# A change to a kernel

A Trainium2 kernel in Tile for eight cores. Each change is traced through the code before it is run; then its result is given, and at the end why.

## The inputs

From the reference program:

~~~python
D_MODEL = 1024
BATCH = 1
SEQ = 512
DEPTH = 2
HEAD_DIM = 64
HEADS_PER_GROUP = 4
GROUP_WIDTH = HEADS_PER_GROUP * HEAD_DIM
N_MIXERS = 4
D_MIX = N_MIXERS * GROUP_WIDTH
MLA_Q_RANK = 192
MLA_KV_RANK = 128
MLA_NOPE_DIM = HEAD_DIM
MLA_ROPE_DIM = 32
MLA_V_DIM = HEAD_DIM
ROPE_THETA = 10000.0
Q_BLOCK = 128
MOBA_BLOCK = 256
MOBA_TOPK = 3
MOBA_Q_CHUNK = 32
CONV_WIDTH = 31
NUM_BUCKETS = 32
MAX_DISTANCE = 1024
NORM_EPS = 1e-6
COLS_MLA = MLA_Q_RANK + MLA_KV_RANK + MLA_ROPE_DIM
COLS_SB = 3 * GROUP_WIDTH
COLS_MOBA = 3 * GROUP_WIDTH
COLS_CONV = 2 * GROUP_WIDTH
COLS_GATE = D_MIX
D_IN_PROJ = COLS_MLA + COLS_SB + COLS_MOBA + COLS_CONV + COLS_GATE
SPLITS = [COLS_MLA, COLS_MLA + COLS_SB, COLS_MLA + COLS_SB + COLS_MOBA,
          COLS_MLA + COLS_SB + COLS_MOBA + COLS_CONV]
kernel_name = "hymba_mla_stickbreak_moba_conformer"
_drawn_inputs = setup_float32
def setup_float32(seed: int = 0) -> dict:
    key = jax.random.key(0)
    ks = jax.random.split(key, 16)
    f32 = jnp.float32
    def nrm(k, shape, fan_in):
        return jax.random.normal(k, shape, f32) * (fan_in ** -0.5)
    def gain(k, shape):
        return 1.0 + 0.05 * jax.random.normal(k, shape, f32)
    return {
        "x": jax.random.normal(ks[0], (BATCH, SEQ, D_MODEL), f32),
        "pre_norm_g": gain(ks[1], (DEPTH, D_MODEL)),
        "w_in": nrm(ks[2], (DEPTH, D_MODEL, D_IN_PROJ), D_MODEL),
        "mla_q_norm_g": gain(ks[3], (DEPTH, MLA_Q_RANK)),
        "mla_w_uq": nrm(ks[4], (DEPTH, MLA_Q_RANK, HEADS_PER_GROUP * (MLA_NOPE_DIM + MLA_ROPE_DIM)), MLA_Q_RANK),
        "mla_kv_norm_g": gain(ks[5], (DEPTH, MLA_KV_RANK)),
        "mla_w_ukv": nrm(ks[6], (DEPTH, MLA_KV_RANK, HEADS_PER_GROUP * (MLA_NOPE_DIM + MLA_V_DIM)), MLA_KV_RANK),
        "rel_bias": 0.2 * jax.random.normal(ks[7], (NUM_BUCKETS, HEADS_PER_GROUP), f32),
        "conv_dw_w": nrm(ks[8], (DEPTH, CONV_WIDTH, GROUP_WIDTH), CONV_WIDTH),
        "conv_dw_b": 0.02 * jax.random.normal(ks[9], (DEPTH, GROUP_WIDTH), f32),
        "conv_ln_g": gain(ks[10], (DEPTH, GROUP_WIDTH)),
        "conv_ln_b": 0.02 * jax.random.normal(ks[11], (DEPTH, GROUP_WIDTH), f32),
        "conv_pw_w": nrm(ks[12], (DEPTH, GROUP_WIDTH, GROUP_WIDTH), GROUP_WIDTH),
        "conv_pw_b": 0.02 * jax.random.normal(ks[13], (DEPTH, GROUP_WIDTH), f32),
        "w_out": nrm(ks[14], (DEPTH, D_MIX, D_MODEL), D_MIX),
        "post_norm_g": gain(ks[15], (DEPTH, D_MODEL)),
    }
def setup_float32(seed=0):
    import zlib
    import numpy as np
    out = dict(_drawn_inputs(seed))
    spreads = {}
    factors = {'mla_q_norm_g': 6.989,
     'mla_kv_norm_g': 3.938,
     'conv_ln_b': 3.807,
     'conv_dw_b': 2.779,
     'conv_pw_b': 3.793}
    for name, (base, spread) in spreads.items():
        noise = np.random.default_rng([zlib.crc32(name.encode()), seed]).standard_normal(out[name].shape)
        drawn = base * np.exp(spread * noise) if base else spread * noise
        out[name] = __import__('jax').numpy.asarray(drawn.astype(out[name].dtype))
    for name, factor in factors.items():
        out[name] = (out[name] * factor).astype(out[name].dtype)
    return out
def setup_inputs():
    return {k: jnp.asarray(v).astype(jnp.bfloat16) for k, v in setup_float32(0).items()}
~~~

## The kernel

This version passes the check below.

~~~python
import contextlib
import math
import types
import numpy as np
import concourse.bass as bass
from concourse import mybir
BF = mybir.dt.bfloat16
F32 = mybir.dt.float32
F32R = mybir.dt.float32r
ACT = mybir.ActivationFunctionType
OP = mybir.AluOpType
AX = mybir.AxisListType
GROUPS = [list(range(8))]
EPS = 1e-6
NEG = -30000.0
ORDERS = ((
    "hq cast K kT Q CV qT SM kmr cem ce zcm KN VM km UQ xg nmb zc XS G vml x4 r12 qm TAP Pb qmr gem MS sp "
    "cvs ge CT V csrc nma tc Db Pa bst CUM vsm crs Da MT cn AT PTbA PTbD ST sg aT PVO cv2 PTaA oas2 "
    "PVS csem GC oas1 cse PTaD to gecm PVM gec sT obs PW tm OP1 sgc yc OP2 ym OP3 "
), (
    "hq CV Q cem ce K qT xg XS kmr kT VM x4 UQ SM vml qm r12 KN nmb TAP km G cvs qmr Pb zcm CT Db zc "
    "MS csrc gem tc V nma bst Pa sp vsm crs ge cn MT Da ST CUM PTbD cv2 PTbA AT csem aT sg PVO PTaD "
    "PTaA oas2 PVS cse oas1 PVM obs to sT tm PW OP1 yc ym OP2 OP3 "
))
BUCKET_STARTS = [1, 2, 3, 4, 5, 6, 7, 8, 9, 10, 11, 12, 13, 14, 15, 16,
                 21, 27, 35, 46, 59, 77, 99, 128, 166, 216, 280, 363, 470]
def input_shard_spec():
    return {"x": (None, ("core_a", "core_b", "hbm"), None)}
def bf16_array(a):
    import ml_dtypes
    return np.asarray(a, np.float32).astype(ml_dtypes.bfloat16)
def constants():
    p = np.arange(128)
    ident = np.eye(128)
    anti = np.eye(128)[::-1]
    neg_tri = -(p[:, None] >= p[None, :]).astype(np.float32)
    neg_one = -np.ones((128, 128))
    pair = ((p[:, None] % 64) == (p[None, :] % 64)).astype(np.float32) / 1024.0
    per_half = []
    for hf in range(2):
        row = 64 * (p // 32) + p % 32 + 32 * hf
        sb = np.concatenate(
            [np.where(128 * kb + p[:, None] < row[None, :], 0.0, NEG) for kb in range(2)], 1)
        k = np.arange(256)
        ml = np.where(k[None, :] <= row[:, None], 0.0, NEG)
        per_half.append(np.concatenate([anti, neg_tri, neg_one, sb, ml], 1))
    cb = bf16_array(np.stack(per_half))
    freqs = (10000.0 ** (-np.arange(16, dtype=np.float32) / 16)).astype(np.float32)
    ang = np.arange(512, dtype=np.float32)[:, None] * freqs[None, :]
    cos, sin = np.cos(ang).astype(np.float32), np.sin(ang).astype(np.float32)
    cf = np.zeros((8, 128, 320), np.float32)
    scale = 96 ** -0.5
    for r in range(8):
        hf = r % 2
        c, s = cos[64 * r:64 * r + 64], sin[64 * r:64 * r + 64]
        cf[r, 64:96, 0:64] = np.concatenate([c, c], 1).T
        cf[r, 96:128, 0:64] = np.concatenate([-s, s], 1).T
        q = np.arange(256)
        row = 64 * (q // 32) + q % 32 + 32 * hf
        cf[r, 64:96, 64:320] = np.concatenate([cos[row], cos[row]], 1).T * scale
        cf[r, 96:128, 64:320] = np.concatenate([-sin[row], sin[row]], 1).T * scale
    d = 511 - np.arange(1024)
    bucket = np.searchsorted(np.array(BUCKET_STARTS), np.maximum(d, 0), side="right")
    onehot = np.zeros((33, 1024), np.float32)
    for i in range(1024):
        onehot[bucket[i] if d[i] >= 0 else 32, i] = 1.0
    sel = np.zeros((128, 4, 9))
    for r in range(4):
        for g in range(8):
            if 4 * g + r <= 30:
                sel[30 - 4 * g - r, r, g] = 1.0
        sel[31, r, 8] = 1.0
    eye4 = (p[:, None] % 32 == np.arange(32)[None, :]).astype(np.float32)
    return cb, cf, bf16_array(onehot), bf16_array(
        np.concatenate([ident, pair, sel.reshape(128, 36), eye4], 1))
def kernel(tc, ins, outs):
    nc = tc.nc
    cb_np, cf_np, oh_np, ip_np = constants()
    cb_dram = nc.inline_tensor(cb_np, "const_bf")
    cf_dram = nc.inline_tensor(cf_np, "const_f32")
    ip_dram = nc.inline_tensor(ip_np, "const_ident")
    oh_dram = nc.inline_tensor(oh_np, "const_onehot")
    bvec = nc.dram_tensor("bias_vec", [4096], BF)
    spid = nc.sync.partition_id()
    sh, shf = spid // 2, spid % 2
    tpid = nc.tensor.partition_id()
    thf = tpid % 2
    ppid = nc.gpsimd.partition_id()
    phf = ppid % 2
    w_in, w_out = ins["w_in"], ins["w_out"]
    with tc.sbuf_pool(name="sb", bufs=1) as sb, \
            tc.psum_pool(name="ps", bufs=1) as pp, contextlib.ExitStack() as stack:
        def st(name, shape, dt=BF):
            return sb.tile(shape, dt, name=name)
        def tmp(name, shape, dt=BF):
            return sb.tile(shape, dt, name=name, tag=name)
        def bank(b, dt=F32):
            return pp.tile([128, 512 if dt == F32 else 1024], dt, name=f"bank{b}", tag=f"b{b}")
        def order(inst, after, sync=True):
            cls = mybir.DependencyClass.Sync if sync else mybir.DependencyClass.NoSync
            tc.add_manual_dep(inst.ins, after.ins.name,
                              mybir.DependencyInfo(cls, mybir.DependencyReason.DATA), reason="order")
        def load(out, in_, after=None, eng=None):
            d = (eng or nc.sync).dma_start(out=out, in_=in_)
            if after is not None:
                order(d, after)
            return d
        class InOrder:
            def __init__(self, eng):
                self.eng, self.last = eng, None
            def follow(self, inst):
                if self.last is not None:
                    order(inst, self.last, sync=False)
                self.last = inst
                return inst
            def __getattr__(self, name):
                call = getattr(self.eng, name)
                return lambda *a, **k: self.follow(call(*a, **k))
        pe, pool, vec, act = (InOrder(e) for e in (nc.tensor, nc.gpsimd, nc.vector, nc.scalar))
        xb = st("xb", [128, 512])
        for half in (1, 0):
            load(out=xb[64 * half:64 * half + 64, :], in_=ins["x"][0][:, 512 * half:512 * half + 512],
                 eng=nc.scalar if half else nc.sync)
        ip = st("ip", [128, 324])
        nc.sync.dma_start(out=ip[:], in_=ip_dram[:, :])
        ident, pair_b = ip[:, 0:128], ip[:, 128:256]
        cb_src = cb_dram[bass.ds(shf, 1)].rearrange("o p n -> (o p) n")
        cb = st("cb", [128, 896])
        anti = cb[:, 0:128]
        neg_tri, neg_one = cb[:, 128:256], cb[:, 256:384]
        sb_mask = cb[:, 384:640].rearrange("p (k q) -> p k q", k=2)
        ml_mask = cb[:, 640:896]
        cf = st("cf", [128, 320], F32)
        junkw = st("junkw", [128, 512])
        x4 = st("x4", [128, 544])
        epst = st("epst", [128, 1], F32)
        pool.memset(junkw[:], 0.0)
        pair = st("pair", [128, 128], F32)
        vec.tensor_copy(pair[:], pair_b)
        def warm(n):
            w = bank(7)
            for _ in range(n):
                pe.matmul(w[:], junkw[:, 0:128], junkw[:], start=True, stop=True)
        warm(5)
        gpre = st("gpre", [128, 2, 512])
        gpost = st("gpost", [128, 2, 512])
        def load_gain(t, src, l, after=None):
            for half in range(2):
                a = src[l:l + 1, 512 * half:512 * half + 512]
                load(out=t[64 * half:64 * half + 64, l], in_=bass.AP(
                    tensor=a.tensor, offset=a.offset, ap=[[0, 64], [1, 512]]), after=after,
                     eng=nc.sync if after or not half else nc.scalar)
        load_gain(gpre, ins["pre_norm_g"], 0)
        nc.scalar.preload_act_table_set("natural_log_exp_and_others")
        def load_gains(after):
            for half in range(2):
                a = ins["post_norm_g"][:, 512 * half:512 * half + 512]
                load(out=gpost[64 * half:64 * half + 64], in_=bass.AP(
                    tensor=a.tensor, offset=a.offset, ap=[[0, 64], [1024, 2], [1, 512]]), after=after)
            load_gain(gpre, ins["pre_norm_g"], 1, after)
        dwraw = st("dwraw", [32, 2, 32])
        oh = sb.tile([33, 1024], BF, name="oh", tag="yn")
        relb = st("relb", [33, 4])
        vec.memset(relb[32:33, :], NEG)
        wms = [st(f"wm{l}", [128, 8, 384]) for l in range(2)]
        wqkvs = [st(f"wqkv{l}", [128, 8, 3, 2, 64]) for l in range(2)]
        wcs = [st(f"wc{l}", [128, 8, 2, 32]) for l in range(2)]
        wghs = [st(f"wgh{l}", [128, 8, 3, 64]) for l in range(2)]
        wgcs = [st(f"wgc{l}", [128, 8, 256]) for l in range(2)]
        wos = [st(f"wo{l}", [128, 8, 1024]) for l in range(2)]
        def wi(l):
            return w_in[l].rearrange("(c p) n -> p c n", p=128)
        def load_wm(l, after=None):
            wm = wms[l]
            load(out=wm[:, :, 0:352], in_=wi(l)[:, :, 0:352], after=after)
        def swap_wm(l):
            wm = wms[l]
            pool.tensor_copy(wm[:, :, 352:368], wm[:, :, 336:352])
            pool.tensor_copy(wm[:, :, 368:384], wm[:, :, 320:336])
        def load_qkv(l, i, after=None):
            for m in range(2):
                d = load(out=wqkvs[l][:, :, i, m, :],
                         in_=wi(l)[:, :, bass.ds(352 + 768 * m + 256 * i + sh * 64, 64)], after=after)
            return d
        def load_wc(l, after=None):
            for i in range(2):
                d = load(out=wcs[l][:, :, i, :], in_=wi(l)[:, :, bass.ds(1888 + 256 * i + spid * 32, 32)],
                         after=after)
            return d
        def load_wg(l, after=None):
            for m in range(3):
                load(out=wghs[l][:, :, m], in_=wi(l)[:, :, bass.ds(2400 + 256 * m + sh * 64, 64)], after=after)
        def load_wgc(l, after=None):
            load(out=wgcs[l][:], in_=wi(l)[:, :, 3168:3424], after=after)
        def load_wo(l, after, parts=range(4)):
            for n in parts:
                if n < 2:
                    load(out=wos[l][64 * n:64 * n + 64, 0:4, :],
                         in_=w_out[l][256 * n + 256:256 * n + 512].rearrange("(h d) n -> d h n", d=64),
                         after=after)
                else:
                    c, row = ((6, 768), (4, 0))[n - 2]
                    load(out=wos[l][:, c:c + 2, :],
                         in_=w_out[l][row:row + 256].rearrange("(c p) n -> p c n", p=128), after=after)
        load_wm(0)
        load_qkv(0, 1)
        glat = st("glat", [128, 2, 3])
        load(out=glat[:, :, 0], in_=ins["mla_q_norm_g"][:, 0:128].rearrange("o p -> p o"), eng=nc.gpsimd)
        load(out=glat[0:64, :, 1], in_=ins["mla_q_norm_g"][:, 128:192].rearrange("o p -> p o"), eng=nc.gpsimd)
        load(out=glat[:, :, 2], in_=ins["mla_kv_norm_g"][:, :].rearrange("o p -> p o"), eng=nc.gpsimd)
        load(out=cf[:], in_=cf_dram[bass.ds(spid, 1)].rearrange("o p n -> (o p) n"))
        pool.memset(x4[:, 0:32], 0.0)
        pool.memset(epst[:], EPS)
        load(out=dwraw[0:31], in_=ins["conv_dw_w"][:, :, bass.ds(ppid * 32, 32)].rearrange("l t c -> t l c"),
             eng=nc.gpsimd)
        load(out=dwraw[31:32], eng=nc.gpsimd,
             in_=ins["conv_dw_b"][:, bass.ds(ppid * 32, 32)].rearrange("(o l) c -> o l c", o=1))
        load(out=relb[0:32, :], in_=ins["rel_bias"][:, :], eng=nc.gpsimd)
        load(out=oh[:], in_=oh_dram[:, :], eng=nc.gpsimd)
        uqa = st("uqa", [128, 2, 96])
        uqb = st("uqb", [64, 2, 96])
        uq = ins["mla_w_uq"]
        ukv = st("ukv", [128, 2, 128])
        bv = sb.tile([4, 1024], BF, name="bv", tag="ge")
        hank = st("hank", [128, 2, 512])
        lnp = st("lnp", [128, 2, 2, 2])
        lnpf = st("lnpf", [128, 2, 2, 2], F32)
        wpw = st("wpw", [128, 2, 2, 256])
        pwb = st("pwb", [128, 2, 2])
        def bias_table():
            for i in range(2):
                ps = bank(5 + 2 * i)
                pe.matmul(ps[0:4, :], relb[:], oh[:, 512 * i:512 * i + 512], start=True, stop=True)
                (vec.tensor_copy if i else act.copy)(bv[:, 512 * i:512 * i + 512], ps[0:4, :])
        def store_bias(after):
            d = load(out=bvec[:].rearrange("(h n) -> h n", h=4), in_=bv[:])
            order(d, after, sync=False)
        def load_hank():
            for pb in range(4):
                a = bvec[bass.ds(sh * 1024 + 32 + 64 * pb - 32 * shf, 1)]
                load(out=hank[32 * pb:32 * pb + 32], in_=bass.AP(
                    tensor=a.tensor, offset=a.offset, ap=[[1, 32], [256, 2], [1, 512]]))
        def load_mla(after):
            load(out=uqa[:], in_=uq[:, 0:128, bass.ds(sh * 96, 96)].rearrange("l r n -> r l n"), after=after)
            load(out=uqb[:], in_=uq[:, 128:192, bass.ds(sh * 96, 96)].rearrange("l r n -> r l n"), after=after)
            load(out=ukv[:], in_=ins["mla_w_ukv"][:, :, bass.ds(sh * 128, 128)].rearrange("l r n -> r l n"),
                 after=after)
        def load_small(after):
            small = [(lnp[:, n], src.rearrange("l (c p) -> p l c", p=128))
                     for n, src in enumerate((ins["conv_ln_g"], ins["conv_ln_b"]))]
            small.append((pwb[:], ins["conv_pw_b"].rearrange("l (c p) -> p l c", p=128)))
            small.append((wpw[:].rearrange("p l c n -> p (l c) n"),
                          ins["conv_pw_w"].rearrange("l (c p) n -> p (l c) n", p=128)))
            for out, in_ in small:
                load(out=out, in_=in_, after=after)
        ident_r = st("ident_r", [128, 128], F32R)
        vec.tensor_copy(ident_r[:], ident)
        ones = st("ones", [128, 128])
        vec.memset(ones[:], 1.0)
        ones15 = st("ones15", [128, 128])
        vec.memset(ones15[:], 1.5)
        wuqa = st("wuqa", [128, 2, 128], F32R)
        wuqb = st("wuqb", [64, 2, 128], F32R)
        wukv = st("wukv", [128, 2, 128], F32R)
        def cast_mla():
            for dst, src in ((wuqa, uqa), (wuqb, uqb)):
                pool.tensor_copy(dst[:, :, 0:96], src[:])
                pool.tensor_copy(dst[:, :, 96:112], src[:, :, 80:96])
                pool.tensor_copy(dst[:, :, 112:128], src[:, :, 64:80])
            pool.tensor_copy(wukv[:], ukv[:])
        dwts = [st(f"dwt{l}", [128, 9], F32) for l in range(2)]
        wdw = [st(f"wdw{l}", [128, 8, 32]) for l in range(2)]
        def taps_table():
            ps = bank(3)
            for l in range(2):
                for r in range(4):
                    pe.matmul(ps[32 * r:32 * r + 32, 9 * l:9 * l + 9], dwraw[:, l, :],
                              ip[0:32, 256 + 9 * r:265 + 9 * r], start=True, stop=True,
                              tile_position=(0, 32 * r))
            for l in range(2):
                vec.tensor_copy(dwts[l][:], ps[:, 9 * l:9 * l + 9])
            for l in range(2):
                pool.tensor_tensor(wdw[l][:], ip[:, 292:324].unsqueeze(1).to_broadcast([128, 8, 32]),
                                   dwts[l][:, 0:8].unsqueeze(2).to_broadcast([128, 8, 32]), OP.mult)
        def rsqrt(out, in_):
            act.activation(out, in_, ACT.Ln, bias=epst[0:out.shape[0], :])
            act.activation(out, out, ACT.Exp, scale=-0.5)
        def rstd_pair(name, ss):
            ps = bank(3)
            pe.matmul(ps[:, 0:1], pair[:], ss, start=True, stop=True)
            r = tmp(name, [128, 1], F32)
            rsqrt(r[:], ps[:, 0:1])
            return r
        def sum_squares(name, src):
            junk = tmp("sqjunk", [128, 512])
            ss = tmp(name, [128, 1], F32)
            act.activation(junk[:], src, ACT.Square, accum_out=ss[:])
            return ss
        hgs_all = [[st(f"hg{l}{i}", [128, 4, 8, 64]) for i in range(2)] for l in range(2)]
        lgs = [st(f"lg{l}", [128, 3, 8, 64], F32R) for l in range(2)]
        cgs = [st(f"cg{l}", [64, 8, 32]) for l in range(2)]
        obgs = [st(f"obg{l}", [64, 8, 32]) for l in range(2)]
        oags = [st(f"oag{l}", [128, 8, 32]) for l in range(2)]
        xalls = [st(f"xall{i}", [128, 8, 256]) for i in range(2)]
        every = hgs_all[0] + hgs_all[1] + lgs + cgs + obgs + oags + xalls
        evt = st("evt", [1, 16])
        cc = stack.enter_context(
            tc.collective(replica_groups=GROUPS, shared_outs=[t[:] for t in every], sems=14))
        slots = list(cc.sems)
        def broadcast(dst, src, pattern, how):
            recv = slots.pop(0)
            with tc.high_priority():
                inc = cc.remote_dma_broadcast_einops(dst, src, remote_sem=recv, **{how: pattern})
                pool.follow(cc.last_trigger)
                cc.wait_inc(recv, inc, acquire=[dst])
                e = pool.memset(evt[0:1, len(slots):len(slots) + 1], 0.0)
            return e
        stats = [st(f"stat{q}", [128, 4], F32) for q in range(2)]
        vec.memset(stats[1][:], 0.0)
        wrow = [4 * (k % 2) + k // 2 for k in range(8)]
        def mm(*a, **k):
            k["skip_group_check"] = True
            return pe.matmul(*a, **k)
        def sig_min(e, v):
            vec.tensor_scalar(e, v, -40.0, None, OP.max)
        def sig_act(e):
            act.activation(e, e, ACT.Exp, scale=-1.0)
            act.activation(e, e, ACT.Ln, bias=1.0)
            act.activation(e, e, ACT.Exp, scale=-1.0)
        def times(out, a, b):
            vec.tensor_tensor(out, a, b, OP.mult)
        xcur = xb[:]
        for l in range(2):
            wm, wqkv, wc, wgh, wgc, wo = wms[l], wqkvs[l], wcs[l], wghs[l], wgcs[l], wos[l]
            if l == 0:
                junk = tmp("yg", [128, 512], F32)
                act.activation(junk[:], xcur, ACT.Square, accum_out=stats[0][:, 3:4])
                rstd = rstd_pair("prs", stats[0][:, 3:4])
                warm(3)
            h = tmp("h", [128, 512], F32R)
            tps = (bank(2), bank(4))
            hgs = hgs_all[l]
            hts = []
            htl = tmp("htl", [128, 8, 64])
            halves = [slice(256 * i, 256 * i + 256) for i in range(2)]
            for cols in halves:
                vec.scalar_tensor_tensor(h[:, cols], xcur[:, cols], rstd[:], gpre[:, l, cols],
                                               OP.mult, OP.mult)
            for i, cols in enumerate(halves):
                for j in (2 * i, 2 * i + 1):
                    mm(tps[i][:, 128 * (j % 2):128 * (j % 2) + 128], h[:, 128 * j:128 * j + 128], ident_r[:],
                       start=True, stop=True)
                ht = st(f"ht{l}{i}", [128, 4, 64])
                (act.copy if i else vec.tensor_copy)(
                    ht[:].rearrange("p c r -> p (c r)"), tps[i][:, 0:256])
                e_h = broadcast(hgs[i][:], ht[:], "R p c a -> S p c R a", how="repeat")
                hts.append(ht)
            for i in range(2):
                vec.tensor_tensor(
                    htl[:, 4 * i:4 * i + 4].rearrange("p c r -> p (c r)"), tps[i][:, 0:256],
                    hts[i][:].rearrange("p c r -> p (c r)"), OP.subtract)
            def own(k):
                return hts[k // 4][:, k % 4, :]
            def full(k):
                return hgs[k // 4], k % 4
            if l == 0:
                swap_wm(0)
                warm(2)
            else:
                load_wg(1, e_h)
            sg, sgc = tmp("sg", [128, 384]), tmp("sgc", [128, 128])
            gec = tmp("gec", [128, 128], F32)
            def gate_mm(b):
                gcp = bank(b)
                for o in range(2):
                    for k in range(8):
                        mm(gcp[:, 64 * o:64 * o + 64], wgc[:, wrow[k], 128 * o:128 * o + 128], own(k),
                           start=k == 0, stop=k == 7)
                return gcp
            def gate_pre():
                sig_min(gec[:], gcp[:, 0:128])
                sig_act(gec[:])
                times(sgc[:], gcp[:, 0:128], gec[:])
            lat = bank(6)
            latv = lat[:, 0:192].rearrange("p (s r) -> p s r", s=3)
            pieces = ((0, 0, 0, 128), (2, 0, 192, 320), (1, 0, 128, 192), (1, 64, 320, 384))
            for n in range(2):
                for s, p0, c0, c1 in pieces:
                    p1 = p0 + c1 - c0
                    for k in range(8):
                        mm(latv[p0:p1, s, :], wm[:, wrow[k], c0:c1], htl[:, k, :] if n else own(k),
                           start=n == 0 and s == 0 and k == 0, stop=k == 7 and n == 1,
                           tile_position=(0, p0))
            lsq = tmp("lsq", [128, 3, 64])
            act.activation(lsq[:], latv, ACT.Square)
            if l:
                gcp = gate_mm(5)
            else:
                warm(1)
            lst = bank(4)
            mm(lst[:, 0:64], ones[:], lsq[:, 0, :], start=True, stop=False)
            mm(lst[:, 0:64], ones[0:64, :], lsq[0:64, 1, :], start=False, stop=True)
            mm(lst[:, 64:128], ones15[:], lsq[:, 2, :], start=True, stop=True)
            if l == 0:
                taps_table()
                bias_table()
                store_bias(e_h)
                load_qkv(0, 0, after=e_h)
                load_wc(0, after=e_h)
                load(out=cb[:], in_=cb_src[:, :], after=e_h)
                load_mla(e_h)
                load_hank()
            lrs = tmp("lrs", [128, 2, 64], F32)
            lts = st(f"lts{l}", [128, 3, 64], F32R)
            pool.memset(lts[96:128, 1, :].bitcast(F32), 0.0)
            k1 = tmp("k1", [96, 64], F32)
            k2 = tmp("k2", [96, 64], F32)
            vec.tensor_tensor(k1[64:96, :], latv[64:96, 1, :], cf[64:96, 0:64], OP.mult)
            vec.tensor_tensor(k2[64:96, :], latv[96:128, 1, :], cf[96:128, 0:64], OP.mult)
            vec.tensor_tensor(lts[64:96, 1, :], k1[64:96, :], k2[64:96, :], OP.add)
            act.activation(lrs[:].rearrange("p s r -> p (s r)"), lst[:, 0:128], ACT.Ln,
                                 bias=epst[:], scale=1.0 / 192)
            act.activation(lrs[:], lrs[:], ACT.Exp, scale=-0.5)
            for s, n, r in ((0, 128, 0), (1, 64, 0), (2, 128, 1)):
                vec.scalar_tensor_tensor(lts[0:n, s, :], latv[0:n, s, :], glat[0:n, l, s:s + 1],
                                               lrs[0:n, r, :], OP.mult, OP.mult)
            lg = lgs[l]
            e_l = broadcast(lg[:], lts[:], "R p s a -> S p s R a", how="repeat")
            if l == 0:
                load_wg(0, e_l)
                load_qkv(0, 2, after=e_l)
                load_small(e_l)
                load_wgc(0, after=e_l)
                load_wo(0, e_l, (0, 1))
            else:
                gate_pre()
                load_wo(1, e_l, (0, 1, 2))
            hq = tmp("hq", [128, 8, 256])
            def moba_mask(s, t):
                n = 512 if t else 256
                mm(s[:, 0:n], anti, hank[:, 1 - t, 0:n], start=False, stop=True)
            def mla_mask(s, t):
                mm(s[:, 256 * t:256 * t + 256], ident, ml_mask, start=False, stop=True)
            class Softmax:
                def __init__(self, tag):
                    self.tag = tag
                def maxes(self):
                    self.nm = tmp(f"nm{self.tag}", [128, 2], F32)
                    for t, s in enumerate(self.s):
                        vec.tensor_reduce(self.nm[:, t:t + 1], s, AX.X, OP.max, negate=True)
                def exps(self):
                    self.rs = tmp(f"rs{self.tag}", [128, 2], F32)
                    self.P = tmp(f"P{self.tag}", [128, 768])
                    for t, (s, lo, n) in enumerate(zip(self.s, (0, 256), (256, 512))):
                        act.activation(self.P[:, lo:lo + n], s, ACT.Exp,
                                       bias=self.nm[:, t:t + 1], accum_out=self.rs[:, t:t + 1])
                def norm(self):
                    vec.reciprocal(self.rs[:], self.rs[:])
                    self.D = tmp(f"D{self.tag}", [128, 2, 128])
                    vec.tensor_tensor(self.D[:], ident.unsqueeze(1).to_broadcast([128, 2, 128]),
                                      self.rs[:].unsqueeze(2).to_broadcast([128, 2, 128]), OP.mult)
                def transposes(self, banks):
                    P, D = self.P, self.D
                    self.pa, self.pb = bank(banks[0]), bank(banks[1])
                    for kb in range(2):
                        mm(self.pa[:, 256 * kb:256 * kb + 128], P[:, 128 * kb:128 * kb + 128], D[:, 0, :],
                           start=True, stop=True)
                        mm(self.pa[:, 256 * kb + 128:256 * kb + 256], P[:, 256 + 128 * kb:384 + 128 * kb],
                           D[:, 1, :], start=True, stop=True)
                    for kb in range(2, 4):
                        mm(self.pb[:, 128 * (kb - 2):128 * (kb - 1)], P[:, 256 + 128 * kb:384 + 128 * kb],
                           D[:, 1, :], start=True, stop=True)
                    self.PT = tmp(f"PT{self.tag}", [128, 768])
                def copy_a(self):
                    act.copy(self.PT[:, 0:512], self.pa[:])
                def copy_b(self):
                    vec.tensor_copy(self.PT[:, 512:768], self.pb[:, 0:256])
            def pv(b, v, PT):
                o = bank(b)
                for kb in range(4):
                    for t in range(2):
                        if kb < 2:
                            src = PT[:, 256 * kb + 128 * t:256 * kb + 128 * t + 128]
                        elif t:
                            src = PT[:, 256 + 128 * kb:384 + 128 * kb]
                        else:
                            continue
                        mm(o[64 * t:64 * t + 64, 0:128], v(kb), src, start=kb == 0,
                           stop=kb == (3 if t else 1), tile_position=(0, 64 * t))
                return o
            def gated(dst, o, m):
                for t in range(2):
                    times(dst[:, 4 * t:4 * t + 4].rearrange("p s a -> p (s a)"), o[64 * t:64 * t + 64, 0:128],
                          sg[64 * t:64 * t + 64, 128 * m:128 * m + 128])
            v = types.SimpleNamespace()
            moba, mla = Softmax("b"), Softmax("a")
            kT, qT = tmp("kT", [128, 512]), tmp("qT", [128, 256])
            ce, xg = tmp("ce", [128, 128], F32), tmp("xg", [128, 128])
            zns = (512, 256)
            zcs = [tmp(f"zc{i}", [128, n], F32) for i, n in enumerate(zns)]
            sps = [tmp(f"sp{i}", [128, n]) for i, n in enumerate(zns)]
            km, qm = tmp("km", [96, 512], F32R), tmp("qm", [96, 256], F32R)
            r1, r2 = tmp("r1", [96, 256], F32), tmp("r2", [96, 256], F32)
            vml, vsm = tmp("vml", [128, 4, 64]), tmp("vsm", [128, 4, 2, 64])
            cvs, aT = tmp("cvs", [128, 128]), tmp("aT", [128, 768])
            ge = tmp("gate", [128, 384], F32)
            bst, bag, crs = tmp("bst", [64, 6], F32), tmp("bag", [64, 2], F32), tmp("crs", [64, 1], F32)
            cn = tmp("cn", [64, 256])
            cv2, cse = tmp("cv2", [128, 2, 64], F32), tmp("cse", [128, 128], F32)
            cv2f = cv2[:].rearrange("p c r -> p (c r)")
            sT, yc, ym = (tmp(n, [128, 2, 64]) for n in ("sT", "yc", "ym"))
            csrc, oas, obs = (st(f"{n}{l}", [p, 8, 32]) for n, p in (("csrc", 64), ("oas", 128), ("obs", 64)))
            cg, oag, obg = cgs[l], oags[l], obgs[l]
            cgf = cg[:].rearrange("p r c -> p (r c)")
            ya = oag[:].rearrange("p (c f) a -> p c (f a)", c=4)
            chunks = [(ya[:, c, :], c) for c in range(4)] + [(yc[:, c, :], 6 + c) for c in range(2)] + \
                [(ym[:, c, :], 4 + c) for c in range(2)]
            def zreg(kb, t):
                if kb < 2:
                    return v.z[0][:, 256 * kb + 128 * t:256 * kb + 128 * t + 128]
                return v.z[1][:, 128 * (kb - 2):128 * (kb - 2) + 128]
            def spreg(kb, t):
                if kb < 2:
                    return sps[0][:, 256 * kb + 128 * t:256 * kb + 128 * t + 128]
                return sps[1][:, 128 * (kb - 2):128 * (kb - 2) + 128]
            class Step:
                def K():
                    v.kps = bank(2)
                    for k in range(8):
                        hg, kk = full(k)
                        mm(v.kps[:], wqkv[:, wrow[k], 1].rearrange("p m d -> p (m d)"), hg[:, kk],
                           start=k == 0, stop=k == 7)
                def kT():
                    act.copy(kT[:], v.kps[:])
                def Q():
                    v.qps = bank(3)
                    for k in range(8):
                        hg, kk = full(k)
                        mm(v.qps[:, 0:256], wqkv[:, wrow[k], 0].rearrange("p m d -> p (m d)"),
                           hg[:, kk, :, bass.ds(thf * 32, 32)], start=k == 0, stop=k == 7)
                def qT():
                    act.mul(qT[:], v.qps[:, 0:256], 0.125)
                def hq():
                    for i in range(2):
                        pool.tensor_copy(hq[:, 4 * i:4 * i + 4].rearrange("p c (r a) -> p c r a", r=8),
                                         hgs[i][:, :, :, bass.ds(phf * 32, 32)])
                def CV():
                    v.cp = bank(4)
                    for i in (1, 0):
                        for k in range(8):
                            hg, kk = full(k)
                            for j in range(4):
                                mm(v.cp[32 * j:32 * j + 32, 128 * i:128 * i + 128], wc[:, wrow[k], i, :],
                                   hg[:, kk, 2 * j:2 * j + 2, :], start=k == 0, stop=k == 7,
                                   tile_position=(0, 32 * j))
                def cem():
                    sig_min(ce[:], v.cp[:, 128:256])
                def ce():
                    sig_act(ce[:])
                def xg():
                    times(xg[:], v.cp[:, 0:128], ce[:])
                def SM():
                    v.z = (bank(0), bank(1))
                    moba.s = (bank(5)[:, 0:256], bank(6)[:])
                    def sb(kb):
                        ks = kT[0:64, 128 * kb:128 * kb + 128]
                        out, t0 = (v.z[0][:, 256 * kb:256 * kb + 256], 0) if kb < 2 else (zreg(kb, 1), 128)
                        mm(out, ks, qT[0:64, t0:256], start=kb in (0, 2), stop=False, tile_position=(0, 0))
                    def mo(t):
                        mm(moba.s[t], qT[64:128, 128 * t:128 * t + 128], kT[64:128, 0:256 + 256 * t],
                           start=True, stop=False, tile_position=(64, 0))
                    for fn, n in ((sb, 0), (mo, 1), (sb, 1), (sb, 2), (mo, 0), (sb, 3)):
                        fn(n)
                    for kb in range(4):
                        mm(zreg(kb, kb // 2), ident, sb_mask[:, kb % 2, :], start=False, stop=False)
                    for t in (1, 0):
                        n = 256 + 256 * t
                        mm(moba.s[t], anti, hank[:, 1 - t, 0:n], start=False, stop=True)
                def zcm():
                    for zc, z, n in zip(zcs, v.z, zns):
                        vec.tensor_scalar(zc[:], z[:, 0:n], 30.0, None, OP.min)
                def zc():
                    for zc in zcs:
                        act.activation(zc[:], zc[:], ACT.Exp)
                        act.activation(zc[:], zc[:], ACT.Ln, bias=1.0)
                def sp():
                    for sp, zc, z, n in zip(sps, zcs, v.z, zns):
                        vec.tensor_tensor(sp[:], z[:, 0:n], zc[:], OP.max)
                nmb, Pb, Db = moba.maxes, moba.exps, moba.norm
                def UQ():
                    v.ups = getattr(v, "ups", None) or bank(3)
                    mm(v.ups[:, 0:256], wuqa[:, l, :], lg[:, 0, :, bass.ds(thf * 32, 32)], start=True, stop=False)
                    mm(v.ups[:, 0:256], wuqb[:, l, :], lg[0:64, 1, :, bass.ds(thf * 32, 32)], start=False,
                       stop=True)
                def KN():
                    v.knp = bank(2)
                    mm(v.knp[:], wukv[:, l, :], lg[:, 2], start=True, stop=True)
                def VM():
                    v.ups = getattr(v, "ups", None) or bank(3)
                    for t in range(4):
                        mm(v.ups[:, 256 + 64 * t:320 + 64 * t],
                           lg[:, 2, 2 * t:2 * t + 2, :].rearrange("p r a -> p (r a)"),
                           wukv[:, l, 64:128], start=True, stop=True)
                def kmr():
                    pool.tensor_copy(km[64:96, :].rearrange("p (r a) -> p r a", r=8), lg[64:96, 1])
                def km():
                    act.copy(km[0:64, :], v.knp[0:64, :])
                def qm():
                    act.mul(qm[0:64, :], v.ups[0:64, 0:256], 96 ** -0.5)
                def r12():
                    vec.tensor_tensor(r1[64:96, :], v.ups[64:96, 0:256], cf[64:96, 64:320], OP.mult)
                    vec.tensor_tensor(r2[64:96, :], v.ups[96:128, 0:256], cf[96:128, 64:320], OP.mult)
                def qmr():
                    vec.tensor_tensor(qm[64:96, :], r1[64:96, :], r2[64:96, :], OP.add)
                def vml():
                    vec.tensor_copy(vml[:], v.ups[:, 256:512].rearrange("p (t d) -> p t d", t=4))
                def XS():
                    v.xs = bank(4)
                    mm(v.xs[:, 0:4], junkw[:, 0:128], junkw[:, 0:4], start=True, stop=False)
                    for j in range(4):
                        for r in range(4):
                            n = min(128, 512 - 128 * j - r)
                            mm(v.xs[32 * r:32 * r + 32, 128 * j + r:128 * j + r + n],
                               ident[:, 32 * j:32 * j + 32], xg[:, 0:n], start=False, stop=j == 3,
                               tile_position=(0, 32 * r))
                def x4():
                    vec.tensor_copy(x4[:, 32:544], v.xs[:])
                def TAP():
                    v.cv = bank(4)
                    for g in range(8):
                        for j in range(4):
                            c0 = 32 + 128 * j - 4 * g
                            mm(v.cv[32 * j:32 * j + 32, 0:128], wdw[l][:, g, :], x4[:, c0:c0 + 128],
                               start=g == 0, stop=g == 7, tile_position=(0, 32 * j))
                def cvs():
                    act.activation(cvs[:], v.cv[:, 0:128], ACT.Identity, bias=dwts[l][:, 8:9])
                def CT():
                    v.ctp = bank(4, BF)
                    for i in range(2):
                        pe.transpose(v.ctp[0:64, 128 * i:128 * i + 128], cvs[:, 64 * i:64 * i + 64], ident)
                def csrc():
                    vec.tensor_copy(
                        csrc[:].rearrange("p (j i) c -> p i j c", i=2),
                        v.ctp[0:64, 0:256].rearrange("p (i j c) -> p i j c", i=2, j=4))
                def cast():
                    cast_mla()
                def tc():
                    e = broadcast(cg[:], csrc[:], "R p S a -> S p R a", how="rearrange")
                    if l == 0:
                        load_wo(0, e, (2, 3))
                        load_gains(e)
                        load_qkv(1, 0, after=e)
                    else:
                        load_wo(1, e, (3,))
                def V():
                    v.vps = bank(5)
                    for t in range(4):
                        for k in range(8):
                            hg, kk = full(k)
                            mm(v.vps[:, 128 * t:128 * t + 128],
                               hg[:, kk, 2 * t:2 * t + 2, :].rearrange("p r a -> p (r a)"),
                               wqkv[:, wrow[k], 2].rearrange("p m d -> p (m d)"), start=k == 0, stop=k == 7)
                def vsm():
                    vec.tensor_copy(vsm[:].rearrange("p t m d -> p (t m d)"), v.vps[:])
                def MS():
                    mla.s = (bank(3)[:, 0:256], bank(2)[:])
                    for t, s in enumerate(mla.s):
                        mm(s, qm[:, 128 * t:128 * t + 128], km[:, 0:256 + 256 * t], start=True, stop=False)
                        mm(s[:, 256 * t:256 * t + 256], ident, ml_mask, start=False, stop=True)
                nma, Pa, Da = mla.maxes, mla.exps, mla.norm
                def CUM():
                    za, zb = v.z
                    mm(za[:, 0:256], neg_tri, sps[0][:, 0:256], start=False, stop=False)
                    mm(za[:, 0:256], neg_one, sps[0][:, 256:512], start=False, stop=False)
                    mm(za[:, 256:512], neg_tri, sps[0][:, 256:512], start=False, stop=False)
                    for kb in range(2):
                        for k2 in (2, 3):
                            mm(zreg(kb, 1), neg_one, spreg(k2, 1), start=False, stop=k2 == 3)
                    mm(zb[:, 0:256], neg_tri, sps[1][:], start=False, stop=False)
                    mm(zb[:, 0:128], neg_one, sps[1][:, 128:256], start=False, stop=True)
                def aT():
                    act.activation(aT[:, 0:512], v.z[0][:], ACT.Exp)
                    act.activation(aT[:, 512:768], v.z[1][:, 0:256], ACT.Exp)
                def MT():
                    moba.transposes((6, 5))
                PTbA, PTbD = moba.copy_a, moba.copy_b
                def AT():
                    mla.transposes((2, 3))
                PTaA, PTaD = mla.copy_a, mla.copy_b
                def G():
                    v.gp = bank(7)
                    for m in (1, 2, 0):
                        for k in range(8):
                            for t in range(2):
                                mm(v.gp[64 * t:64 * t + 64, 128 * m:128 * m + 128], wgh[:, wrow[k], m],
                                   hq[:, k, 128 * t:128 * t + 128], start=k == 0, stop=k == 7,
                                   tile_position=(0, 64 * t))
                def gem():
                    sig_min(ge[:], v.gp[:, 0:384])
                def ge():
                    sig_act(ge[:])
                def sg():
                    times(sg[:], v.gp[:, 0:384], ge[:])
                def PVS():
                    v.osb = pv(0, lambda kb: vsm[:, kb, 0, :], aT)
                def PVO():
                    v.omo = pv(6, lambda kb: vsm[:, kb, 1, :], moba.PT)
                def PVM():
                    v.oml = pv(1, lambda kb: vml[:, kb, :], mla.PT)
                def oas1():
                    gated(oas[0:64], v.osb, 1)
                def oas2():
                    gated(oas[64:128], v.omo, 2)
                def to():
                    broadcast(oag[:], oas[:], "R p S a -> S p R a", how="rearrange")
                def obs():
                    gated(obs[:], v.oml, 0)
                def tm():
                    e = broadcast(obg[:], obs[:], "R p S a -> S p R a", how="rearrange")
                    if l == 0:
                        load_wm(1, after=e)
                        load_qkv(1, 1, after=e)
                        load_wc(1, after=e)
                        load_wgc(1, after=e)
                        load_qkv(1, 2, after=e)
                        swap_wm(1)
                def bst():
                    vec.bn_stats(bst[:], cgf)
                    vec.bn_aggr(bag[:], bst[:])
                def crs():
                    rsqrt(crs[:], bag[:, 1:2])
                def cn():
                    vec.tensor_scalar(cn[:], cgf, bag[:, 0:1], crs[:], OP.subtract, OP.mult)
                    if l == 0:
                        vec.tensor_copy(lnpf[:], lnp[:])
                def ST():
                    v.stp = bank(4, BF)
                    for c in range(2):
                        pe.transpose(v.stp[:, 64 * c:64 * c + 64], cn[:, 128 * c:128 * c + 128],
                                     ident[0:64, 0:64])
                def cv2():
                    for c in range(2):
                        vec.tensor_scalar(cv2[:, c, :], v.stp[:, 64 * c:64 * c + 64], lnpf[:, 0, l, c:c + 1],
                                          lnpf[:, 1, l, c:c + 1], OP.mult, OP.add)
                def csem():
                    sig_min(cse[:], cv2f)
                def cse():
                    sig_act(cse[:])
                def sT():
                    pool.tensor_tensor(sT[:].rearrange("p c r -> p (c r)"), cv2f, cse[:], OP.mult)
                def GC():
                    v.gcp = gate_mm(6)
                def gecm():
                    sig_min(gec[:], v.gcp[:, 0:128])
                def gec():
                    sig_act(gec[:])
                def sgc():
                    times(sgc[:], v.gcp[:, 0:128], gec[:])
                def PW():
                    v.pw = bank(4)
                    for o in range(2):
                        for c in range(2):
                            mm(v.pw[:, 64 * o:64 * o + 64], wpw[:, l, c, 128 * o:128 * o + 128], sT[:, c, :],
                               start=c == 0, stop=c == 1)
                def yc():
                    for o in range(2):
                        vec.scalar_tensor_tensor(yc[:, o, :], v.pw[:, 64 * o:64 * o + 64], pwb[:, l, o:o + 1],
                                                 sgc[:, 64 * o:64 * o + 64], OP.add, OP.mult)
                def ym():
                    obv = obg[:].rearrange("p (g o f) a -> p g o (f a)", g=2, o=2)
                    for o in range(2):
                        vec.tensor_copy(ym[64 * o:64 * o + 64], obv[:, :, o, :])
                def OP1():
                    v.yps = (bank(2), bank(5))
                    out_proj(0, 4)
                def OP2():
                    out_proj(4, 6)
                def OP3():
                    out_proj(6, 8)
                def W():
                    warm(2)
            def out_proj(lo, hi):
                for q in range(2):
                    for n in range(lo, hi):
                        y, c = chunks[n]
                        for half in range(2):
                            c0 = 512 * half + 256 * q
                            mm(v.yps[q][64 * half:64 * half + 64, 0:256], y, wo[:, c, c0:c0 + 256],
                               start=n == 0, stop=n == 7, tile_position=(0, 64 * half))
            for name in ORDERS[l].split():
                if "." in name:
                    name, part = name.split(".")
                getattr(Step, name)()
            yps = v.yps
            junks = [tmp(f"sqjunk{n}", [128, 256]) for n in range(3)]
            yg = tmp("yg", [128, 512], F32)
            def squares(src, q, c):
                act.activation(junks[c // 2][:], src, ACT.Square, accum_out=stats[q][:, c:c + 1])
            def scaled(q):
                vec.tensor_tensor(yg[:, halves[q]], yps[q][:, 0:256], gpost[:, l, halves[q]], OP.mult)
                if l == 0:
                    vec.tensor_tensor_reduce(junks[2][:], yg[:, halves[q]], xcur[:, halves[q]], 2.0, 0.0,
                                             OP.mult, OP.add, stats[q][:, 1:2])
            def pooled(c0, c1, b=3):
                ps = bank(b)
                for q in range(2):
                    mm(ps[:, 0:c1 - c0], pair[:], stats[q][:, c0:c1], start=q == 0, stop=q == 1)
                return ps
            scaled(0)
            squares(yps[1][:, 0:256], 1, 0)
            scaled(1)
            squares(yps[0][:, 0:256], 0, 0)
            warm(3)
            sp_ = pooled(0, 1)
            r = tmp("yr", [128, 1], F32)
            if l == 0:
                for q in range(2):
                    squares(yg[:, halves[q]], q, 2)
                rsqrt(r[:], sp_[:, 0:1])
                warm(1)
                sp_ = pooled(1, 4, 4)
                warm(6)
                spc = tmp("spc", [128, 3], F32)
                vec.tensor_copy(spc[:], sp_[:, 0:3])
                spe = tmp("spe", [128, 1], F32)
                vec.tensor_scalar(spe[:], spc[:, 2:3], EPS, None, OP.add)
                tt = tmp("ytt", [128, 1], F32)
                vec.scalar_tensor_tensor(tt[:], spc[:, 1:2], r[:], spc[:, 0:1], OP.mult, OP.add)
                rstd = tmp("yrstd", [128, 1], F32)
                act.activation(rstd[:], tt[:], ACT.Ln, bias=spe[:], scale=r[:])
                act.activation(rstd[:], rstd[:], ACT.Exp, scale=-0.5)
            else:
                rsqrt(r[:], sp_[:, 0:1])
            xn = st(f"xn{l}", [128, 512], F32 if l == 0 else BF)
            for cols in halves:
                vec.scalar_tensor_tensor(xn[:, cols], yg[:, cols], r[:], xcur[:, cols], OP.mult, OP.add)
            xcur = xn[:]
        for i in range(2):
            xall = xalls[i]
            broadcast(xall[:], xcur[:, 256 * i:256 * i + 256], "R p f -> S p R f", how="repeat")
            for half in range(2):
                lo = 512 * half + 256 * i
                nc.sync.dma_start(out=outs[0][0][:, lo:lo + 256].rearrange("(r p) d -> p r d", p=64),
                                  in_=xall[64 * half:64 * half + 64])
~~~

## The check

Each version is built for the chip and then run in the instruction-level simulator with its race detector on. The run must end, and the outputs must be finite and agree with the reference within bounds. A version can fail by a data race, a semaphore race, a deadlock, NaN or inf, wrong values, a read of memory that it has not written, or a refusal by the build. The simulator fills memory that was never written with NaN and refuses most reads of bytes that still belong to an earlier tile. Tile gives a tile its slot at its first write; tiles of one tag take their slots in the order in which the code first writes them, while other ready work may be reordered; a deadlock over slots is found when the kernel is built.

## Change 1, to the kernel above

~~~diff
--- before.py
+++ after.py
@@ -232,9 +232,8 @@
                 ps = bank(5 + 2 * i)
                 pe.matmul(ps[0:4, :], relb[:], oh[:, 512 * i:512 * i + 512], start=True, stop=True)
                 (vec.tensor_copy if i else act.copy)(bv[:, 512 * i:512 * i + 512], ps[0:4, :])
-        def store_bias(after):
-            d = load(out=bvec[:].rearrange("(h n) -> h n", h=4), in_=bv[:])
-            order(d, after, sync=False)
+        def store_bias():
+            act.dma_start(out=bvec[:].rearrange("(h n) -> h n", h=4), in_=bv[:])
         def load_hank():
             for pb in range(4):
                 a = bvec[bass.ds(sh * 1024 + 32 + 64 * pb - 32 * shf, 1)]
@@ -404,12 +403,10 @@
             if l == 0:
                 taps_table()
                 bias_table()
-                store_bias(e_h)
                 load_qkv(0, 0, after=e_h)
                 load_wc(0, after=e_h)
                 load(out=cb[:], in_=cb_src[:, :], after=e_h)
                 load_mla(e_h)
-                load_hank()
             lrs = tmp("lrs", [128, 2, 64], F32)
             lts = st(f"lts{l}", [128, 3, 64], F32R)
             pool.memset(lts[96:128, 1, :].bitcast(F32), 0.0)
@@ -421,6 +418,9 @@
             act.activation(lrs[:].rearrange("p s r -> p (s r)"), lst[:, 0:128], ACT.Ln,
                                  bias=epst[:], scale=1.0 / 192)
             act.activation(lrs[:], lrs[:], ACT.Exp, scale=-0.5)
+            if l == 0:
+                store_bias()
+                load_hank()
             for s, n, r in ((0, 128, 0), (1, 64, 0), (2, 128, 1)):
                 vec.scalar_tensor_tensor(lts[0:n, s, :], latv[0:n, s, :], glat[0:n, l, s:s + 1],
                                                lrs[0:n, r, :], OP.mult, OP.mult)
@@ -431,10 +431,9 @@
                 load_qkv(0, 2, after=e_l)
                 load_small(e_l)
                 load_wgc(0, after=e_l)
-                load_wo(0, e_l, (0, 1))
             else:
                 gate_pre()
-                load_wo(1, e_l, (0, 1, 2))
+                load_wo(1, e_l, (0, 1))
             hq = tmp("hq", [128, 8, 256])
             def moba_mask(s, t):
                 n = 512 if t else 256
@@ -647,11 +646,10 @@
                 def tc():
                     e = broadcast(cg[:], csrc[:], "R p S a -> S p R a", how="rearrange")
                     if l == 0:
-                        load_wo(0, e, (2, 3))
+                        load_wo(0, e)
                         load_gains(e)
-                        load_qkv(1, 0, after=e)
                     else:
-                        load_wo(1, e, (3,))
+                        load_wo(1, e, (2, 3))
                 def V():
                     v.vps = bank(5)
                     for t in range(4):
@@ -720,6 +718,7 @@
                     if l == 0:
                         load_wm(1, after=e)
                         load_qkv(1, 1, after=e)
+                        load_qkv(1, 0, after=e)
                         load_wc(1, after=e)
                         load_wgc(1, after=e)
                         load_qkv(1, 2, after=e)
~~~

### Trace

1. The hunks in order.
 - `store_bias` loses its argument and its NoSync edge on `e_h`. The store of `bv` [4,1024] into DRAM `bvec` moves from `nc.sync` to `act.dma_start`.
 - The `l == 0` block after `bias_table()` loses `store_bias(e_h)` and `load_hank()`.
 - Both calls reappear after the two `lrs` activations, before the `lts` loop.
 - After `e_l`: layer 0 no longer loads `wo` parts 0 and 1; layer 1 loads parts 0, 1 rather than 0, 1, 2.
 - In `Step.tc`: layer 0 loads all four `wo` parts and drops `load_qkv(1, 0)`; layer 1 loads parts 2, 3.
 - In `Step.tm`, layer 0: `load_qkv(1, 0, after=e)` is inserted between `load_qkv(1, 1)` and `load_wc(1)`.
 No tile, tag, bank or collective semaphore is added.

2. Is `act.dma_start` a legal call through the wrapper? `InOrder.__getattr__` fetches `nc.scalar.dma_start` and returns `self.follow(call(...))`. `follow` calls `order(inst, self.last, sync=False)`, which needs `inst.ins`; `load` already hands DMA results from `nc.sync` to `order`, so a DMA result carries `.ins`. The Trainium skill's DMA page says plain transfers may be issued from SP or ACT; source and destination are both bf16, so no cast arises that would need GpSimd. Both sides are 4 by 1024. Legal.

3. Who writes `bv` before the store? `bias_table` writes columns 0:512 with `act.copy` (i=0) and 512:1024 with `vec.tensor_copy` (i=1). Both are traced before the store, with the same tile `bv` as destination, so the store has a RAW dependency on both. The first writer shares the issuing engine, but a DMA reading it still depends on its completion; the dependency is recorded from tile accesses, not from queue position. The second is cross-engine and takes a semaphore wait on the ACT sequencer. `bv` has tag "ge"; the later gate tile is `tmp("gate", ...)` with tag "gate", so the slot has no later occupant.

4. Can the ACT wait close a cycle? On ACT the chain around it is: bias copy, `lrs` Ln, `lrs` Exp, store, then layer 0's next ACT work (`act.copy(kT)` and so on). The store waits for the vec copy of `ps` bank 7, which waits for the PE matmul on `relb` and `oh`, which come from gpsimd-queue loads with no `after`. On vec that copy precedes `k1`, `k2` and the `lts` products. None of these waits for anything ACT does after the store. The `lts` products need `lrs`, which comes before the store. No cycle.

5. Does the `hank` read follow the store? `load_hank` issues four sync DMAs; for pb=0 with sh=0, shf=0 the start is `bvec[32]`, for pb=3 it is 224, and the pattern [1,32],[256,2],[1,512] spans up to 224+31+256+511 = 1022, inside head 0's 1024. For sh=3, shf=1, pb=0 the start is 3072+32-32 = 3072 and for pb=3 it is 3264, whose last element is 4062, inside 4096. Store and read are now on different queues, and the DMA page of the Trainium skill says that DMAs are unordered without a completion wait even on one queue, so sharing sync would never have supplied the order. The order must come from the recorded RAW on `bvec`. Is it recorded? The read's AP carries `tensor=a.tensor`, the same DRAM handle that the store writes, and it is traced after the store in program order; its offset is a register value, which calls for a conservative overlap. The removed edge `order(d, after, sync=False)` never tied the read to the store: it tied the store to `e_h`, without synchronisation. So nothing that ordered this pair was removed. The tracker's handling of a bare DRAM tensor is not printed, a residual risk; Tile is described as tracking RAW through every instruction and supplying all semaphores.

6. Was the `e_h` edge needed for memory? `e_h` is the pool memset to `evt` after the arrival of `hgs`. Store and `hank` touch neither. Its loss only lets the store start earlier or later.

7. Could `load_hank` block sync forever? Its predecessors on sync wait for `e_h` (`load_qkv(0,0)`, `load_wc`, `cb`, `load_mla`), and it waits for the ACT store, which by step 4 needs `wm`, the `glat`-free part of the latent path and gpsimd loads, all issued earlier. Later sync loads wait for `e_l`, whose broadcast needs `lts`, which does not need `hank`. The first reader of `hank` is `SM`, after it in program order. Closed.

8. Is every `wo` part still loaded once? Layer 0: `load_wo(0, e)` uses `parts=range(4)`: n=0 and 1 fill partitions 0:64 and 64:128 of c 0:4, n=2 fills c 6:8, n=3 fills c 4:6. Layer 1: (0,1) then (2,3), the same coverage. Their readers `OP1`, `OP2`, `OP3` come after `tc` in both orders: in `ORDERS[0]` `tc` precedes `Pa`, in `ORDERS[1]` it precedes `V`. No weight is read before a traced writer.

9. Does the moved `load_qkv(1, 0)` precede its reader? `wqkvs[1][:, :, 0]` is read by layer 1's `Q`. `tm` in layer 0 is traced in layer 0's loop, before layer 1 starts, so a RAW wait covers it. It writes i=0 for m=0 and 1, with starts 352+sh*64 and 1120+sh*64; `load_qkv(1, 1)` and `(1, 2)` fill the other two. All three thirds have a writer, and `wqkv1` is its own tile.

10. Do names and scopes hold? In `Step.tc`, `e` is local and `order` closes over the kernel's `tc`, since class attributes do not shadow enclosing names inside functions. `store_bias()` and its single call agree on no argument. The 14 collective slots are consumed as 6 per layer plus 2, unaltered.

11. Could the sync waits on `e` in `tm` stall another core? Each `e` needs only the peers' broadcasts of the same stage, triggered from pool, and the moved loads feed layer 1's `Q`, after those broadcasts. No loop across cores appears.

12. Weighing: the riskiest new access is the `hank` read of `bvec` across queues, closed by the traced RAW on the handle `a.tensor`; the `bv` read from ACT is closed by both writers being traced first. The rest moves loads while keeping their writers ahead of their readers. The forecast is a pass, with the untold DRAM tracking as the main doubt.

Verdict before the run: it passes the check (chance of passing: 86 in 100).

### Result

The version passed the check.

## Why change 1 passed

A near version produced NaN or inf:

~~~text
concourse.bass_interp.WorkerFailure: Worker process crashed during simulation: 1 (exit code 1), 4 (exit code 1), 8 (exit code 1)
Worker 1 raised bass_rust.NonfiniteError: bias_vec has 32768 nan elements, 100%
(The other workers' errors are in this exception's `raised`, and on stderr.)
~~~

From that version to this one:

~~~diff
--- before.py
+++ after.py
@@ -408,5 +408,4 @@
                 load(out=cb[:], in_=cb_src[:, :], after=e_h)
                 load_mla(e_h)
-                load_hank()
             lrs = tmp("lrs", [128, 2, 64], F32)
             lts = st(f"lts{l}", [128, 3, 64], F32R)
@@ -422,4 +421,5 @@
             if l == 0:
                 store_bias()
+                load_hank()
             for s, n, r in ((0, 128, 0), (1, 64, 0), (2, 128, 1)):
                 vec.scalar_tensor_tensor(lts[0:n, s, :], latv[0:n, s, :], glat[0:n, l, s:s + 1],
~~~

The place most easily broken is the trip of the bias table through DRAM. `store_bias()` writes `bvec` from `bv`, and `load_hank()` reads it back into `hank` on another queue. This version calls them in that order in the same block, `store_bias()` and then `load_hank()`, so the read is traced after a write of the same DRAM handle and Tile makes it wait for the data. The language text says that Tile tracks read-after-write and supplies the semaphores; the Trainium skill's DMA page says that only a completion wait orders two such DMAs.

The near version differs only in where `load_hank()` stands. It stood right after `load_mla(e_h)`, ahead of `store_bias()`. A read traced before the only write has nothing to wait for, so it finds unwritten DRAM. The message says so: `bias_vec has 32768 nan elements, 100%`. The tensor has 4096 elements; 32768 is what one `load_hank` DMA covers, 32 × 2 × 512, with overlaps. Not one element had been stored.

The removed edge `order(d, after, sync=False)` joined the store to `e_h`, not to the read, so its loss opens nothing. The other moved loads, of `wo` and `load_qkv(1, 0)`, still precede `OP1` to `OP3` and layer 1's `Q`.

On a chip. No chip run of this version is shown, and a pass in the simulator leaves that open.

The trace in hindsight. Steps 6 and 11 are wrong about what `e` stands for. `cc.wait_inc(recv, inc, acquire=[dst])` only declares the coming count: it executes nothing, and this core's later accesses of `dst` wait for it. The `pool.memset` of `evt` does not touch `dst`, so `e_h` comes after this core's own trigger in Pool's order, not "after the arrival of `hgs`", and the loads ordered on `e` in `tm` do not wait for the peers' broadcasts of the same stage. Both conclusions stand, since the store and `hank` touch neither buffer, and the wait in `tm` needs only peers' broadcasts of earlier stages, which do not need the moved loads, so it cannot close a loop across cores. The forecast was right, and step 5 decided it: the read is "traced after the store in program order" on the same handle. Recounted, its ranges hold: 224+31+256+511 = 1022 and 3264+31+256+511 = 4062, inside 1024 and 4096. Step 8's coverage of `wo`, step 9's starts 352 and 1120 and step 10's 14 slots also recount.

Step 5 rested partly on a guess about how a DRAM tensor is tracked, since those lines are not printed. The passing run, with the race detector on, settles that the order holds here. It likewise settles step 4's and step 7's question of a cycle. The near version's run shows what the opposite order of tracing costs.

To carry over. When a change moves a store to DRAM or the load that reads it back, check that the store still comes first in the traced code; a read traced before the only write gets no dependency on it.
